# A change to a kernel

A Trainium2 kernel in Tile for eight cores. Each change is traced through the code before it is run; then its result is given, and at the end why.

## The inputs

From the reference program:

~~~python
D_MODEL = 1024
BATCH = 1
SEQ = 256
DEPTH = 2
N_META = 16
N_MIXERS = 2
POOL_WINDOWS = (2, 4, 8, 16)
N_POOL_GROUPS = len(POOL_WINDOWS)
POOL_GROUP = D_MODEL // N_POOL_GROUPS
DIFF_HEAD_DIM = 64
DIFF_HEADS = D_MODEL // (2 * DIFF_HEAD_DIM)
D_FF = 256 * ((8 * D_MODEL // 3 + 255) // 256)
Q_BLOCK = 128
EPS = 1e-6
N_POOL_LAYERS = (DEPTH + 1) // 2
N_ATTN_LAYERS = DEPTH // 2
kernel_name = 'hybrid_pool_diffattn_macaron'
_drawn_inputs = setup_float32
def setup_float32(seed: int = 0) -> dict:
    key = jax.random.key(0)
    ks = jax.random.split(key, 20)
    f32 = jnp.float32
    nrm = lambda k, s, sc: jax.random.normal(k, s, f32) * sc
    gain = lambda k, s: 1.0 + 0.02 * jax.random.normal(k, s, f32)
    NP, NA = N_POOL_LAYERS, N_ATTN_LAYERS
    return {
        'x': jax.random.normal(ks[0], (BATCH, SEQ, D_MODEL), f32),
        'meta_tokens': nrm(ks[1], (N_META, D_MODEL), 1.0),
        'ffn_norm_pre': gain(ks[2], (DEPTH, 2, D_MODEL)),
        'ffn_norm_post': gain(ks[3], (DEPTH, 2, D_MODEL)),
        'ffn_w1': nrm(ks[4], (DEPTH, 2, D_MODEL, D_FF), D_MODEL ** -0.5),
        'ffn_w3': nrm(ks[5], (DEPTH, 2, D_MODEL, D_FF), D_MODEL ** -0.5),
        'ffn_w2': nrm(ks[6], (DEPTH, 2, D_FF, D_MODEL), D_FF ** -0.5),
        'mix_norm_pre': gain(ks[7], (DEPTH, D_MODEL)),
        'mix_norm_post': gain(ks[8], (DEPTH, D_MODEL)),
        'pool_w': nrm(ks[9], (NP, N_POOL_GROUPS, POOL_GROUP, POOL_GROUP), POOL_GROUP ** -0.5),
        'pool_b': nrm(ks[10], (NP, N_POOL_GROUPS, POOL_GROUP), 0.01),
        'pool_scale': 1.0 + 0.1 * jax.random.normal(ks[11], (NP, D_MODEL), f32),
        'attn_w_qkv': nrm(ks[12], (NA, D_MODEL, 3 * D_MODEL), D_MODEL ** -0.5),
        'attn_w_o': nrm(ks[13], (NA, D_MODEL, D_MODEL), D_MODEL ** -0.5),
        'attn_lambda_q1': nrm(ks[14], (NA, DIFF_HEAD_DIM), 0.1),
        'attn_lambda_k1': nrm(ks[15], (NA, DIFF_HEAD_DIM), 0.1),
        'attn_lambda_q2': nrm(ks[16], (NA, DIFF_HEAD_DIM), 0.1),
        'attn_lambda_k2': nrm(ks[17], (NA, DIFF_HEAD_DIM), 0.1),
        'attn_subln': gain(ks[18], (NA, 2 * DIFF_HEAD_DIM)),
    }
def setup_float32(seed=0):
    import zlib
    import numpy as np
    out = dict(_drawn_inputs(seed))
    spreads = {}
    factors = {'ffn_norm_post': 3.119,
     'attn_lambda_q1': 200.0,
     'attn_subln': 200.0,
     'mix_norm_pre': 3.01,
     'mix_norm_post': 3.499}
    for name, (base, spread) in spreads.items():
        noise = np.random.default_rng([zlib.crc32(name.encode()), seed]).standard_normal(out[name].shape)
        drawn = base * np.exp(spread * noise) if base else spread * noise
        out[name] = __import__('jax').numpy.asarray(drawn.astype(out[name].dtype))
    for name, factor in factors.items():
        out[name] = (out[name] * factor).astype(out[name].dtype)
    return out
def setup_inputs():
    return {k: jnp.asarray(v).astype(jnp.bfloat16) for k, v in setup_float32(0).items()}
~~~

## The kernel

This version passes the check below. Lines that stand in the diff are not repeated here, as marked.

~~~python
import math
import concourse.bass as bass
from concourse import mybir
BF = mybir.dt.bfloat16
FP = mybir.dt.float32
HF = mybir.dt.float16
I32 = mybir.dt.int32
ALU = mybir.AluOpType
ACTF = mybir.ActivationFunctionType
AX = mybir.AxisListType
D = 1024
FF = 352
MT = (128, 128, 96)
EPS = 1e-6
HALO = 15
W_OF = (18, 16)
T0_OF = (0, 144)
LAM_INIT = 0.8 - 0.6 * math.exp(-0.3)
PRE, POST, MPRE, MPOST, PB, PS, SUB = 0, 32, 64, 80, 96, 104, 112
WINS = (2, 4, 8, 16)
def input_shard_spec():
    c8 = ("core_a", "core_b", "hbm")
    return {
        "ffn_w1": (None, None, None, c8),
        "ffn_w3": (None, None, None, c8),
        "ffn_w2": (None, None, c8, None),
        "attn_w_o": (None, c8, None),
    }
def kernel(tc, ins, outs):
    nc = tc.nc
    G8 = [list(range(8))]
    out = outs[0]
    nc.scalar.preload_act_table_set("natural_log_exp_and_others")
    with tc.sbuf_pool(name="cst", bufs=1) as cst, tc.sbuf_pool(
        name="wts", bufs=1
    ) as wts, tc.sbuf_pool(name="xch", bufs=1) as xch, tc.sbuf_pool(
        name="wrk", bufs=2
    ) as wrk, tc.psum_pool(name="ps", bufs=2) as ps, tc.tile_pool(
        name="dr", bufs=1, space=bass.MemoryType.DRAM
    ) as dr:
        x0 = wts.tile([128, D], BF, name="x0")
        x1 = wts.tile([128, D], BF, name="x1")
        xm = wts.tile([16, D], BF, name="xm")
        nc.sync.dma_start(out=x0[:], in_=ins["x"][0, 0:128, :])
        nc.scalar.dma_start(out=xm[:], in_=ins["meta_tokens"][:, :])
        vec = wts.tile([113, 128], BF, name="vec")
        nc.scalar.dma_start(out=vec[0:32, :], in_=ins["ffn_norm_pre"].rearrange("a b (t p) -> (a b t) p", p=128))
        nc.scalar.dma_start(out=vec[32:64, :], in_=ins["ffn_norm_post"].rearrange("a b (t p) -> (a b t) p", p=128))
        nc.scalar.dma_start(out=vec[64:80, :], in_=ins["mix_norm_pre"].rearrange("a (t p) -> (a t) p", p=128))
        nc.scalar.dma_start(out=vec[80:96, :], in_=ins["mix_norm_post"].rearrange("a (t p) -> (a t) p", p=128))
        nc.scalar.dma_start(out=vec[96:104, :], in_=ins["pool_b"].rearrange("a g (t p) -> (a g t) p", p=128))
        nc.scalar.dma_start(out=vec[104:112, :], in_=ins["pool_scale"].rearrange("a (t p) -> (a t) p", p=128))
        nc.scalar.dma_start(out=vec[112:113, :], in_=ins["attn_subln"][:, :])
        nc.scalar.dma_start(out=x1[:], in_=ins["x"][0, 128:256, :])
        pbr = wts.tile([1, D], BF, name="pbr")
        nc.scalar.dma_start(out=pbr[:], in_=ins["pool_b"].rearrange("a g p -> a (g p)"))
        lamv = wts.tile([1, 4, 64], BF, name="lamv")
        for i, nm in enumerate(("q1", "k1", "q2", "k2")):
            nc.scalar.dma_start(out=lamv[:, i, :], in_=ins["attn_lambda_" + nm][:, :])
# ... lines 60 to 68 stand in the diff
            for wt, st in ((w1, s1), (w3, s3)):
                for k in range(0, 8, 2):
                    pending.append((wt[:, k : k + 2, :], st[:, k : k + 2, :]))
            for m, ms in enumerate(MT):
                pending.append((w2[0:ms, m, :], s2[m * 128 : m * 128 + ms, :]))
            W1[i, j], W3[i, j], W2[i, j] = w1, w3, w2
        def pump(after=None, n=1):
            for _ in range(n):
                if not pending:
                    return
                o, i = pending.pop(0)
                d = nc.sync.dma_start(out=o, in_=i)
                if after is not None:
                    tc.add_manual_dep(d.ins, after.ins.name, mybir.DependencyInfo(mybir.DependencyClass.Sync, mybir.DependencyReason.DATA), reason="load pacing")
        load_ffn(0, 0)
        pump(n=11)
        pw = wts.tile([128, 8, 256], BF, name="pw")
        pending.append((pw[:], ins["pool_w"][0].rearrange("g (c p) d -> p (g c) d", p=128)))
        load_ffn(0, 1)
        load_ffn(1, 0)
        wqkv = wts.tile([128, 8, 3, 128], BF, name="wqkv")
        pid_s = nc.sync.partition_id()
        sq = ins["attn_w_qkv"][0].rearrange("(k p) f -> p k f", p=128)
        for n in range(3):
            for k in (0, 4):
                pending.append((wqkv[:, k : k + 4, n, :], sq[:, k : k + 4, bass.ds(pid_s * 128 + n * 1024, 128)]))
        wo = wts.tile([128, D], BF, name="wo")
        pending.append((wo[:], ins["attn_w_o"][0]))
        load_ffn(1, 1)
        o1024 = cst.tile([128, 128], BF, name="o1024")
        nc.vector.memset(o1024[:], 1.0 / 1024)
        ones_f = cst.tile([128, 296], FP, name="ones_f")
        nc.vector.memset(ones_f[:], 1.0)
        idf = cst.tile([128, 128], FP, name="idf")
        nc.gpsimd.affine_select(out=idf[:], in_=ones_f[:, 0:128], pattern=[[-1, 128]], compare_op=ALU.is_equal, fill=0.0, base=0, channel_multiplier=1)
        id_h = cst.tile([128, 128], HF, name="id_h")
        nc.vector.tensor_copy(id_h[:], idf[:])
        id_b = cst.tile([128, 128], BF, name="id_b")
        nc.vector.tensor_copy(id_b[:], idf[:])
        band = cst.tile([128, 296], BF, name="band")
# ... lines 109 to 115 stand in the diff
        nc.vector.memset(zer[:], 0.0)
        tri = cst.tile([128, 64], FP, name="tri")
        for c in range(2):
            s = slice(c * 64, c * 64 + 64)
            nc.gpsimd.affine_select(out=tri[s, :], in_=zer[s, :], pattern=[[-1, 64]], compare_op=ALU.is_ge, fill=-1e30, base=0, channel_multiplier=1)
        stk = cst.tile([128, 64], FP, name="stk")
        nc.vector.tensor_add(stk[:], idf[:, 0:64], idf[:, 64:128])
        iot = cst.tile([128, 144], FP, name="iot")
        nc.gpsimd.iota(iot[:], pattern=[[1, 144]], base=1, channel_multiplier=0, allow_small_or_imprecise_dtypes=True)
        pid = nc.vector.partition_id()
        sel = {}
        for nm, g, base in (("am", 0, 0), ("a0", 0, 16), ("b0", 1, 16), ("b1", 1, 144)):
            w = W_OF[g] + HALO
            K = T0_OF[g] - HALO - base
            t = cst.tile([128, w], BF, name="sel_" + nm)
            nc.vector.tensor_copy(t[:], band[:, bass.ds(pid * W_OF[g] + (31 + K), w)])
            sel[nm] = t
        cntA = cst.tile([128, 18], FP, name="cntA")
        nc.vector.tensor_copy(cntA[:], iot[:, bass.ds(pid * 18, 18)])
        invA = cst.tile([128, 4, 18], FP, name="invA")
        for i, w in enumerate(WINS):
            nc.vector.tensor_scalar(invA[:, i, :], cntA[:], float(w), None, ALU.min)
        nc.vector.reciprocal(invA[:], invA[:])
        vps = ps.tile([128, 113], BF, name="vps", tag="S", bufs=1)
        nc.tensor.transpose(vps[:], vec[:], id_b[0:113, 0:113])
        gv = cst.tile([128, 113], FP, name="gv")
        nc.vector.tensor_copy(gv[:], vps[:])
        nc.vector.tensor_scalar(gv[:, 32:64], gv[:, 32:64], 0.5, None, ALU.mult)
        nc.vector.tensor_scalar(gv[:, 112:113], gv[:, 112:113], 1.0 - LAM_INIT, None, ALU.mult)
        psg = cst.tile([128, 8], FP, name="psg")
        nc.vector.tensor_mul(psg[:], gv[:, PS : PS + 8], gv[:, MPOST : MPOST + 8])
        oneb = cst.tile([1, 32], BF, name="oneb")
        nc.vector.memset(oneb[:], 1.0)
        epst = cst.tile([128, 1], FP, name="epst")
        nc.vector.memset(epst[:], EPS)
        def gb(col, w):
            return gv[:, col : col + 8].unsqueeze(2).to_broadcast([128, 8, w])
        lp = cst.tile([1, 2, 64], FP, name="lp")
        nc.vector.tensor_mul(lp[:], lamv[:, 0:3:2, :], lamv[:, 1:4:2, :])
        ld = cst.tile([1, 2], FP, name="ld")
        nc.vector.tensor_reduce(ld[:], lp[:], AX.X, ALU.add)
        le = cst.tile([1, 2], FP, name="le")
        nc.scalar.activation(le[:], ld[:], ACTF.Exp)
        l1 = cst.tile([1, 1], FP, name="l1")
        nc.vector.tensor_sub(l1[:], le[:, 1:2], le[:, 0:1])
        nl = cst.tile([1, 1], FP, name="nl")
        nc.vector.tensor_scalar(nl[:], l1[:], -LAM_INIT, None, ALU.add)
        lps = ps.tile([128, 1], FP, name="lps", tag="S", bufs=1)
        nc.tensor.matmul(lps[:], ones_f[0:1, 0:128], nl[:], start=True, stop=True)
        sgn = cst.tile([128, 1], FP, name="sgn")
        nc.vector.memset(sgn[0:64, :], 1.0)
        nc.vector.tensor_copy(sgn[64:128, :], lps[64:128, :])
        def rsqrt(x, shape, tag, scale=1.0):
            l = wrk.tile(shape, FP, name="rs_l", tag=tag + "l")
            r = wrk.tile(shape, FP, name="rs_r", tag=tag + "r")
            nc.scalar.activation(l[:], x, ACTF.Ln, bias=epst[0 : shape[0], :], scale=scale)
            nc.scalar.activation(r[:], l[:], ACTF.Exp, scale=-0.5)
            return r
        h = {}
        def own(g):
            w = W_OF[g] + HALO
            hp = ps.tile([128, 8, w], FP, name="hp", tag="F", bufs=1)
            srcs = ((xm, sel["am"], 16), (x0, sel["a0"], 128)) if g == 0 else ((x0, sel["b0"], 128), (x1, sel["b1"], 128))
            for ft in range(8):
                for n, (xt, st, k) in enumerate(srcs):
                    nc.tensor.matmul(hp[:, ft, :], xt[0:k, ft * 128 : ft * 128 + 128], st[0:k, :], start=(n == 0), stop=(n == 1))
            ht = xch.tile([128, 8, w], FP, name=f"h0_{g}")
            nc.vector.tensor_copy(ht[:], hp[:])
            h[g] = ht
        hnT = {}
        def first(g):
            n = 8 * W_OF[g]
# ... lines 188 to 200 stand in the diff
            hnT[g] = t
        def hn_k(g, kt):
            t = hnT[g]
            if len(t.shape) == 3:
                return t[:, kt, :]
            return t[:, :, kt, :]
        hid_all = xch.tile([128, 3, HALO + 272], BF, name="hid_all")
        nc.vector.memset(hid_all[:, :, 0:HALO], 0.0)
        NSEM = 22
        cnt = [0]
        bufs = {}
        shared = []
        for st in range(5):
            for g in range(2):
                w = W_OF[g] + (HALO if st == 0 else 0)
                r = xch.tile([128, 8, 8, w], BF, name=f"a2r_{st}{g}")
                bufs["r", st, g] = r
                shared.append(r[:])
        for st in range(4):
            for g in range(2):
                w = W_OF[g]
                bufs["m", st, g] = xch.tile([128, 8, w], HF, name=f"agm_{st}{g}")
                e = xch.tile([128, 8, 8, w], HF, name=f"age_{st}{g}")
                bufs["e", st, g] = e
                shared.append(e[:])
        for g in range(2):
            bufs["m", 4, g] = xch.tile([W_OF[g], D], BF, name=f"fim_{g}")
            e = dr.tile([8 * W_OF[g], D], BF, name=f"fie_{g}")
            bufs["e", 4, g] = e
            shared.append(e[:])
        with tc.collective(replica_groups=G8, shared_outs=shared, sems=NSEM) as cc:
            sems = list(cc.sems)
            def a2a(st, g):
                s, r = bufs["s", st, g], bufs["r", st, g]
                sem = sems.pop()
                inc = cc.remote_dma_broadcast_einops(
                    r[:].rearrange("p r t w -> p r (t w)"),
                    s[:].rearrange("p r t w -> p r (t w)"),
                    remote_sem=sem,
                    rearrange="R p S f -> S p R f",
                )
                cc.wait_inc(sem, inc, acquire=[r[:]])
            def ag(st, g):
                m, e = bufs["m", st, g], bufs["e", st, g]
                sem = sems.pop()
                if st < 4:
                    mi = m[:].rearrange("p t w -> p (t w)")
                    eo = e[:].rearrange("p r t w -> p r (t w)")
                    pat = "R p f -> S p R f"
                else:
                    mi, eo = m[:], e[:]
                    pat = "R p f -> S (R p) f"
                inc = cc.remote_dma_broadcast_einops(eo, mi, remote_sem=sem, repeat=pat)
                cc.wait_inc(sem, inc, acquire=[e[:]])
            def down(st, g, mts, lhs, rhs, ncol, halo):
                w = W_OF[g]
# ... lines 257 to 268 stand in the diff
                                lhs(mi, f0 + f),
                                rhs(mi),
                                start=(mi == 0 and f == 0),
# ... lines 272 to 313 stand in the diff
                if st == 0:
# ... lines 315 to 389 stand in the diff
                else:
                    for n in range(4):
                        nc.vector.scalar_tensor_tensor(df[:, 2 * n : 2 * n + 2, :], srcs[n], 1.0 / WINS[n], hp[:, 2 * n : 2 * n + 2, HALO:], ALU.mult, ALU.subtract)
                Y = ps.tile([128, 8, w], FP, name="Y", tag="F", bufs=1)
                for q in range(4):
                    for dt_ in range(2):
                        t = 2 * q + dt_
# ... lines 397 to 410 stand in the diff
            KT = ((0, 72), (72, 72), (144, 128))
            VT = (vA[:, 0, :], vA[:, 1, :], vB[:])
            qz = xch.tile([128, 4, 128], HF, name="qz")
            nc.gpsimd.memset(qz[:], 0.0)
            def attn(g):
                st = 3
# ... lines 417 to 441 stand in the diff
                    nc.vector.tensor_copy(vA[:], vp[0:72, :, :])
# ... lines 443 to 455 stand in the diff
                    E = wrk.tile([128, 272], BF, name="E", tag="E")
                    sm = wrk.tile([128, 1], FP, name="sm", tag="sm")
                    nc.scalar.activation(E[:, 0:nk], S[:, 0:nk], ACTF.Exp, bias=nm[:], accum_out=sm[:])
                    rc = wrk.tile([128, 1], FP, name="rc", tag="rc")
# ... lines 460 to 476 stand in the diff
                oN = wrk.tile([128, 144], BF, name="oN", tag="oN")
# ... lines 478 to 492 stand in the diff
                ag(4, g)
                e = bufs["e", 4, g]
                if g == 0:
# ... lines 496 to 522 stand in the diff
~~~

## The check

Each version is built for the chip and then run in the instruction-level simulator with its race detector on. The run must end, and the outputs must be finite and agree with the reference within bounds. A version can fail by a data race, a semaphore race, a deadlock, NaN or inf, wrong values, a read of memory that it has not written, or a refusal by the build. The simulator fills memory that was never written with NaN and refuses most reads of bytes that still belong to an earlier tile. Tile gives a tile its slot at its first write; tiles of one tag take their slots in the order in which the code first writes them, while other ready work may be reordered; a deadlock over slots is found when the kernel is built.

## Change 1, to the kernel above

~~~diff
--- before.py
+++ after.py
@@ -60,9 +60,9 @@
         W1, W3, W2 = {}, {}, {}
         pending = []
         def load_ffn(i, j):
-            w1 = wts.tile([128, 8, FF], BF, name=f"w1_{i}{j}")
-            w3 = wts.tile([128, 8, FF], BF, name=f"w3_{i}{j}")
-            w2 = wts.tile([128, 3, D], BF, name=f"w2_{i}{j}")
+            w1 = wts.tile([128, 8, FF], BF, name=f"w1_{i}{j}", tag="w1", bufs=3)
+            w3 = wts.tile([128, 8, FF], BF, name=f"w3_{i}{j}", tag="w3", bufs=3)
+            w2 = wts.tile([128, 3, D], BF, name=f"w2_{i}{j}", tag="w2", bufs=3)
             s1 = ins["ffn_w1"][i, j].rearrange("(k p) f -> p k f", p=128)
             s3 = ins["ffn_w3"][i, j].rearrange("(k p) f -> p k f", p=128)
             s2 = ins["ffn_w2"][i, j]
@@ -109,7 +109,7 @@
         nc.gpsimd.affine_select(out=band[:], in_=ones_f[:], pattern=[[-1, 296]], compare_op=ALU.is_equal, fill=0.0, base=31, channel_multiplier=1)
         o128 = cst.tile([128, 128], BF, name="o128")
         nc.vector.memset(o128[:], 1.0 / 128)
-        warm = ps.tile([128, 128], FP, name="warm", tag="O")
+        warm = ps.tile([128, 128], FP, name="warm", tag="O", bufs=3)
         for _ in range(44):
             nc.tensor.matmul(warm[:], o1024[:], o1024[:], start=True, stop=True)
         zer = cst.tile([128, 64], FP, name="zer")
@@ -188,13 +188,13 @@
             t = xch.tile([128, 8, n], HF, name=f"hn0_{g}")
             parts = ((xm, 16, 0), (x0, 128, 16)) if g == 0 else ((x1, 128, 0),)
             for xt, k, off in parts:
-                junk = wrk.tile([128, D], BF, name="junk", tag="P")
+                junk = wrk.tile([128, D], BF, name="junk", tag="junk", bufs=1)
                 ss = wrk.tile([128, 1], FP, name="ss", tag="ss")
                 nc.scalar.activation(junk[0:k, :], xt[0:k, :], ACTF.Square, accum_out=ss[0:k, :])
                 r = rsqrt(ss[0:k, :], [k, 1], f"n1_{k}", 1.0 / D)
-                xn = wrk.tile([128, D], HF, name="xn", tag="a2s")
+                xn = wrk.tile([128, D], HF, name="xn", tag="xn", bufs=1)
                 nc.vector.tensor_scalar(xn[0:k, :], xt[0:k, :], r[:, 0:1], None, ALU.mult)
-                tp = ps.tile([128, 8, k], HF, name="tp", tag="U")
+                tp = ps.tile([128, 8, k], HF, name="tp", tag="UV", bufs=3)
                 for ft in range(8):
                     nc.tensor.transpose(tp[:, ft, :], xn[0:k, ft * 128 : ft * 128 + 128], id_h[0:k, 0:k])
                 nc.vector.tensor_mul(t[:, :, off : off + k], tp[:], gb(PRE, k))
@@ -257,12 +257,13 @@
                 if halo:
                     s = xch.tile([128, 8, 8, w + HALO], BF, name=f"a2s0_{g}")
                 else:
-                    s = wrk.tile([128, 8, 8, w], BF, name="a2s", tag="a2s")
+                    s = wrk.tile([128, 8, 8, w], BF, name="a2s", tag=f"a2s{g}", bufs=1)
                 bufs["s", st, g] = s
-                for ci, (f0, nf) in enumerate(((0, 3), (3, 3), (6, 2))):
-                    op = ps.tile([128, 3, 160], FP, name="op", tag="O")
-                    nm = len(mts)
-                    for mi, ksz in enumerate(mts):
+                chunks = ((0, 3), (3, 3), (6, 2))
+                ops = [ps.tile([128, 3, 160], FP, name="op", tag="O", bufs=3) for _ in chunks]
+                nm = len(mts)
+                for mi, ksz in enumerate(mts):
+                    for op, (f0, nf) in zip(ops, chunks):
                         for f in range(nf):
                             nc.tensor.matmul(
                                 op[:, f, 0:ncol],
@@ -272,42 +273,18 @@
                                 stop=(mi == nm - 1),
                                 skip_group_check=True,
                             )
-                    def cp(f, o, i):
-                        if ci == 1 or (ci == 2 and f == 1):
-                            nc.vector.tensor_copy(o, i)
-                        else:
-                            nc.scalar.copy(o, i)
-                    for f in range(nf):
-                        if not halo:
-                            break
-                        cp(
-                            f,
-                            s[:, :, f0 + f, HALO : HALO + w],
-                            op[:, f, HALO : HALO + 8 * w].rearrange("p (d j) -> p d j", d=8),
-                        )
-                        cp(
-                            f,
-                            s[:, :, f0 + f, 0:HALO],
-                            op[:, f, 0 : 8 * w].rearrange("p (d j) -> p d j", d=8)[:, :, 0:HALO],
-                        )
-                    if not halo:
-                        for fa, fb in ((0, nf),) if ci < 2 else ((0, 1), (1, 2)):
-                            cp(
-                                fa,
-                                s[:, :, f0 + fa : f0 + fb, :].rearrange("p d f j -> p f d j"),
-                                op[:, fa:fb, 0 : 8 * w].rearrange("p f (d j) -> p f d j", d=8),
-                            )
+                    if mi == nm - 2:
+                        yield 0.6 * (nm - 1), 0.0
+                for ci, (op, (f0, nf)) in enumerate(zip(ops, chunks)):
+                    cp = nc.vector.tensor_copy if ci == 1 else nc.scalar.copy
+                    so = s[:, :, f0 : f0 + nf, :].rearrange("p d f j -> p f d j")
+                    h0 = HALO if halo else 0
+                    cp(so[:, :, :, h0 : h0 + w], op[:, 0:nf, h0 : h0 + 8 * w].rearrange("p f (d j) -> p f d j", d=8))
+                    if halo:
+                        cp2 = nc.scalar.copy if ci == 1 else nc.vector.tensor_copy
+                        cp2(so[:, :, :, 0:HALO], op[:, 0:nf, 0 : 8 * w].rearrange("p f (d j) -> p f d j", d=8)[:, :, :, 0:HALO])
                 a2a(st, g)
-            def silu(u, ms, n):
-                a = wrk.tile([128, 144], FP, name="sl_a", tag="sl_a")[0:ms, 0:n]
-                e = wrk.tile([128, 144], FP, name="sl_e", tag="sl_e")[0:ms, 0:n]
-                nc.scalar.activation(a, u, ACTF.Abs)
-                nc.scalar.activation(e, a, ACTF.Exp, scale=-1.0)
-                nc.scalar.activation(a, e, ACTF.Ln, bias=1.0)
-                nc.vector.scalar_tensor_tensor(e, u, 0.0, a, ALU.min, ALU.subtract)
-                nc.scalar.activation(a, e, ACTF.Exp)
-                nc.vector.tensor_mul(e, a, u)
-                return e
+                yield 0.6, 3.6 if halo else 2.4
             def ffn(st, g, i, j):
                 w1, w3, w2 = W1[i, j], W3[i, j], W2[i, j]
                 n = 8 * W_OF[g]
@@ -315,75 +292,85 @@
                     hid = hid_all
                     off = HALO + T0_OF[g]
                 else:
-                    hid = wrk.tile([128, 3, 144], BF, name="hid", tag="hid")
+                    hid = wrk.tile([128, 3, 144], BF, name="hid", tag=f"hid{g}", bufs=1)
                     off = 0
-                u = ps.tile([128, 3, 144], FP, name="u", tag="U")
-                v = ps.tile([128, 3, 144], FP, name="v", tag="V")
-                for wt, pt in ((w1, u), (w3, v)):
-                    for m, ms in enumerate(MT):
+                for m, ms in enumerate(MT):
+                    uv = ps.tile([128, 2, 144], FP, name="uv", tag="UV", bufs=3)
+                    for x, wt in enumerate((w1, w3)):
                         for k in range(8):
-                            last = nc.tensor.matmul(pt[0:ms, m, 0:n], wt[:, k, m * 128 : m * 128 + ms], hn_k(g, k), start=(k == 0), stop=(k == 7))
+                            last = nc.tensor.matmul(uv[0:ms, x, 0:n], wt[:, k, m * 128 : m * 128 + ms], hn_k(g, k), start=(k == 0), stop=(k == 7))
                         pump(last)
-                for m, ms in enumerate(MT):
-                    su = silu(u[0:ms, m, 0:n], ms, n)
-                    nc.vector.tensor_mul(hid[0:ms, m, off : off + n], su, v[0:ms, m, 0:n])
+                    u, v = uv[0:ms, 0, 0:n], uv[0:ms, 1, 0:n]
+                    c = wrk.tile([128, 144], FP, name="sl_c", tag=f"sl_c{g}")[0:ms, 0:n]
+                    p = wrk.tile([128, 144], FP, name="sl_p", tag=f"sl_p{g}")[0:ms, 0:n]
+                    nc.vector.tensor_scalar(c, u, -42.0, None, ALU.max)
+                    nc.scalar.activation(c, c, ACTF.Exp, scale=-1.0)
+                    nc.vector.tensor_mul(p, u, v)
+                    nc.scalar.activation(c, c, ACTF.Ln, bias=1.0)
+                    nc.scalar.activation(c, c, ACTF.Exp, scale=-1.0)
+                    nc.vector.tensor_mul(hid[0:ms, m, off : off + n], c, p)
+                    yield 1.18, 0.0
                 halo = st == 0
                 c0 = off - HALO if halo else 0
                 ncol = n + HALO if halo else n
-                down(st, g, MT, lambda mi, ft: w2[0 : MT[mi], mi, ft * 128 : ft * 128 + 128], lambda mi: hid[0 : MT[mi], mi, c0 : c0 + ncol], ncol, halo)
+                yield from down(st, g, MT, lambda mi, ft: w2[0 : MT[mi], mi, ft * 128 : ft * 128 + 128], lambda mi: hid[0 : MT[mi], mi, c0 : c0 + ncol], ncol, halo)
             def gather_sum(st, g, ident):
                 r = bufs["r", st, g]
                 w = r.shape[3]
                 F = ps.tile([128, 8, w], FP, name="F", tag="F", bufs=1)
                 for s in range(8):
                     nc.tensor.matmul(F[:].rearrange("p t w -> p (t w)"), ident[:], r[:, s, :, :].rearrange("p t w -> p (t w)"), start=(s == 0), stop=(s == 7))
+                yield 0.6, 0.25
                 return F
-            def mean_sq(t, w):
-                P = wrk.tile([128, 8, w], BF, name="P", tag="P")
+            def mean_sq(g, t, w):
+                P = wrk.tile([128, 8, w], BF, name="P", tag=f"P{g}", bufs=1)
                 nc.scalar.activation(P[:], t, ACTF.Square)
                 S = ps.tile([128, w], FP, name="S", tag="S", bufs=1)
                 for ft in range(8):
                     nc.tensor.matmul(S[:], o1024[:], P[:, ft, :], start=(ft == 0), stop=(ft == 7))
-                return rsqrt(S[:], [128, w], "nw")
+                r = rsqrt(S[:], [128, w], f"nw{g}")
+                yield 0.25, 0.7
+                return r
             def bc(r, w):
                 return r[:].unsqueeze(1).to_broadcast([128, 8, w])
-            def update(F, Fg_of, hcur, w):
-                r1 = mean_sq(F, w)
-                Fg = wrk.tile([128, 8, w], FP, name="Fg", tag="Fg")
+            def update(g, F, Fg_of, hcur, w):
+                r1 = yield from mean_sq(g, F, w)
+                Fg = wrk.tile([128, 8, w], FP, name="Fg", tag=f"Fg{g}", bufs=1)
                 nc.vector.tensor_mul(Fg[:], *Fg_of)
                 cnt[0] += 1
                 hn_ = xch.tile([128, 8, w], FP, name=f"hnew{cnt[0]}")
                 nc.vector.tensor_mul(Fg[:], Fg[:], bc(r1, w))
                 nc.vector.tensor_add(hn_[:], Fg[:], hcur)
                 return hn_
-            def norm(o, hcur, gpre, w):
-                r2 = mean_sq(hcur, w)
-                t = wrk.tile([128, 8, w], FP, name="apn", tag="apn")
+            def norm(g, o, hcur, gpre, w):
+                r2 = yield from mean_sq(g, hcur, w)
+                t = wrk.tile([128, 8, w], FP, name="apn", tag=f"apn{g}", bufs=1)
                 nc.vector.tensor_mul(t[:], hcur, gb(gpre, w))
                 nc.vector.tensor_mul(o, t[:], bc(r2, w))
             def send_norm(st, g, gpre):
-                norm(bufs["m", st, g][:], h[g][:], gpre, W_OF[g])
+                yield from norm(g, bufs["m", st, g][:], h[g][:], gpre, W_OF[g])
                 ag(st, g)
                 hnT[g] = bufs["e", st, g]
+                yield 0.0, 2.0
             def mid_pool(g):
                 w = W_OF[g]
                 wh = w + HALO
-                F = gather_sum(0, g, id_b)
-                h1 = update(F[:], (F[:], gb(POST + 0, wh)), h[g][:], wh)
-                hp = wrk.tile([128, 8, wh], FP, name="hp_n", tag="hp_n")
-                norm(hp[:], h1[:], MPRE + 0, wh)
-                a2 = wrk.tile([128, 8, wh - 1], FP, name="pa2", tag="pa2")
-                a4 = wrk.tile([128, 6, wh - 3], FP, name="pa4", tag="pa4")
-                a8 = wrk.tile([128, 4, wh - 7], FP, name="pa8", tag="pa8")
-                a16 = wrk.tile([128, 2, w], FP, name="pa16", tag="pa16")
+                F = yield from gather_sum(0, g, id_b)
+                h1 = yield from update(g, F[:], (F[:], gb(POST + 0, wh)), h[g][:], wh)
+                hp = wrk.tile([128, 8, wh], FP, name="hp_n", tag="hp_n", bufs=1)
+                yield from norm(g, hp[:], h1[:], MPRE + 0, wh)
+                a2 = wrk.tile([128, 8, wh - 1], FP, name="pa2", tag="pa2", bufs=1)
+                a4 = wrk.tile([128, 6, wh - 3], FP, name="pa4", tag="pa4", bufs=1)
+                a8 = wrk.tile([128, 4, wh - 7], FP, name="pa8", tag="pa8", bufs=1)
+                a16 = wrk.tile([128, 2, w], FP, name="pa16", tag="pa16", bufs=1)
                 nc.vector.tensor_add(a2[:], hp[:, :, 1:], hp[:, :, 0 : wh - 1])
                 nc.vector.tensor_add(a4[:], a2[:, 2:8, 2:], a2[:, 2:8, 0 : wh - 3])
                 nc.vector.tensor_add(a8[:], a4[:, 2:6, 4:], a4[:, 2:6, 0 : wh - 7])
                 nc.vector.tensor_add(a16[:], a8[:, 2:4, 8:], a8[:, 2:4, 0:w])
                 srcs = (a2[:, 0:2, 14 : 14 + w], a4[:, 0:2, 12 : 12 + w], a8[:, 0:2, 8 : 8 + w], a16[:])
-                df = wrk.tile([128, 8, w], HF, name="df", tag="df")
+                df = wrk.tile([128, 8, w], HF, name="df", tag="df", bufs=1)
                 if g == 0:
-                    pd = wrk.tile([128, 8, w], FP, name="pd", tag="pd")
+                    pd = wrk.tile([128, 8, w], FP, name="pd", tag="pd", bufs=1)
                     for n in range(4):
                         nc.vector.tensor_mul(pd[:, 2 * n : 2 * n + 2, :], srcs[n], invA[:, n, :].unsqueeze(1).to_broadcast([128, 2, w]))
                     nc.vector.tensor_sub(df[:], pd[:], hp[:, :, HALO:])
@@ -397,14 +384,15 @@
                         nc.tensor.matmul(Y[:, t, :], pbr[:, t * 128 : t * 128 + 128], oneb[:, 0:w], start=True, stop=False)
                         for ct in range(2):
                             nc.tensor.matmul(Y[:, t, :], pw[:, 2 * q + ct, dt_ * 128 : dt_ * 128 + 128], df[:, 2 * q + ct, :], start=False, stop=(ct == 1))
-                m = wrk.tile([128, 8, w], FP, name="pm", tag="pm")
+                yield 1.5, 0.3
+                m = wrk.tile([128, 8, w], FP, name="pm", tag="pm", bufs=1)
                 nc.vector.tensor_mul(m[:], Y[:], gb(PS, w))
-                h[g] = update(m[:], (Y[:], psg[:].unsqueeze(2).to_broadcast([128, 8, w])), h1[:, :, HALO:], w)
-                send_norm(0, g, PRE + 8)
+                h[g] = yield from update(g, m[:], (Y[:], psg[:].unsqueeze(2).to_broadcast([128, 8, w])), h1[:, :, HALO:], w)
+                yield from send_norm(0, g, PRE + 8)
             def mid(st, g, ident, gpost, gpre):
-                F = gather_sum(st, g, ident)
-                h[g] = update(F[:], (F[:], gb(gpost, W_OF[g])), h[g][:], W_OF[g])
-                send_norm(st, g, gpre)
+                F = yield from gather_sum(st, g, ident)
+                h[g] = yield from update(g, F[:], (F[:], gb(gpost, W_OF[g])), h[g][:], W_OF[g])
+                yield from send_norm(st, g, gpre)
             kT = xch.tile([128, 272], HF, name="kT")
             vA = xch.tile([72, 2, 128], BF, name="vA")
             vB = xch.tile([128, 128], BF, name="vB")
@@ -417,25 +405,34 @@
                 w = W_OF[g]
                 n = 8 * w
                 t0 = T0_OF[g]
-                qp = ps.tile([128, 144], FP, name="qp", tag="U")
-                kp = ps.tile([128, 144], FP, name="kp", tag="V")
-                for k in range(8):
-                    nc.tensor.matmul(qp[:, 0:n], wqkv[:, k, 0, :], hn_k(g, k), start=(k == 0), stop=(k == 7))
-                for k in range(8):
-                    nc.tensor.matmul(kp[:, 0:n], wqkv[:, k, 1, :], hn_k(g, k), start=(k == 0), stop=(k == 7))
+                pr = []
+                for x in range(3):
+                    pt = ps.tile([128, 144], FP, name="qkv", tag="UV", bufs=3)
+                    for k in range(8):
+                        last = nc.tensor.matmul(pt[:, 0:n], wqkv[:, k, x, :], hn_k(g, k), start=(k == 0), stop=(k == 7))
+                        if k % 4 == 3:
+                            pump(last)
+                    pr.append(pt)
+                qp, kp, vtp = pr
                 q0 = 16 if g == 0 else 0
+                for a in (0, 64):
+                    nc.scalar.activation(
+                        qz[a : a + 64, 2 * g : 2 * g + 2, a : a + 64],
+                        qp[a : a + 64, q0 : q0 + 128].rearrange("p (z q) -> p z q", z=2),
+                        ACTF.Copy,
+                        scale=0.125,
+                    )
+                nc.vector.tensor_copy(kT[:, t0 : t0 + n], kp[:, 0:n])
+                vts = wrk.tile([128, 144], BF, name="vts", tag="vts")
+                nc.vector.tensor_copy(vts[:, 0:n], vtp[:, 0:n])
+                yield 1.8, 0.0
+                Ss = []
                 for qt in range(2):
-                    zi = 2 * g + qt
-                    c0 = q0 + qt * 64
-                    nc.scalar.activation(qz[0:64, zi, 0:64], qp[0:64, c0 : c0 + 64], ACTF.Copy, scale=0.125)
-                    nc.scalar.activation(qz[64:128, zi, 64:128], qp[64:128, c0 : c0 + 64], ACTF.Copy, scale=0.125)
-                nc.vector.tensor_copy(kT[:, t0 : t0 + n], kp[:, 0:n])
-                vtp = ps.tile([128, 144], FP, name="vtp", tag="U")
-                for k in range(8):
-                    nc.tensor.matmul(vtp[:, 0:n], wqkv[:, k, 2, :], hn_k(g, k), start=(k == 0), stop=(k == 7))
-                vts = wrk.tile([128, 144], BF, name="vts", tag="vts")
-                nc.scalar.copy(vts[:, 0:n], vtp[:, 0:n])
-                vp = ps.tile([128, 2, 128], BF, name="vp", tag="O")
+                    nk = t0 + q0 + qt * 64 + 64
+                    S = ps.tile([128, 272], FP, name="Sc", tag="UV", bufs=3)
+                    nc.tensor.matmul(S[:, 0:nk], qz[:, 2 * g + qt, :], kT[:, 0:nk], start=True, stop=True)
+                    Ss.append(S)
+                vp = ps.tile([128, 2, 128], BF, name="vp", tag="O", bufs=3)
                 if g == 0:
                     for q in range(2):
                         nc.tensor.transpose(vp[0:72, q, :], vts[:, q * 72 : q * 72 + 72], id_b[:])
@@ -443,13 +440,10 @@
                 else:
                     nc.tensor.transpose(vp[:, 0, :], vts[:, 0:128], id_b[:])
                     nc.vector.tensor_copy(vB[:], vp[:, 0, :])
-                oT = ps.tile([128, 128], FP, name="oT", tag="F", bufs=1)
-                for qt in range(2):
-                    zi = 2 * g + qt
+                Es, Ds = [], []
+                for qt, S in enumerate(Ss):
                     a0 = t0 + q0 + qt * 64
                     nk = a0 + 64
-                    S = ps.tile([128, 272], FP, name="Sc", tag="V")
-                    nc.tensor.matmul(S[:, 0:nk], qz[:, zi, :], kT[:, 0:nk], start=True, stop=True)
                     nc.vector.tensor_add(S[:, a0:nk], S[:, a0:nk], tri[:])
                     nm = wrk.tile([128, 1], FP, name="nm", tag="nm")
                     nc.vector.tensor_reduce(nm[:], S[:, 0:nk], AX.X, ALU.max, negate=True)
@@ -460,17 +454,33 @@
                     nc.vector.reciprocal(rc[:], sm[:])
                     Dg = wrk.tile([128, 64], BF, name="Dg", tag="Dg")
                     nc.vector.tensor_scalar(Dg[:], stk[:], rc[:], sgn[:], ALU.mult, ALU.mult)
-                    kts = [(b, min(sz, nk - b), VT[i]) for i, (b, sz) in enumerate(KT) if b < nk]
-                    aT = ps.tile([128, 3, 64], FP, name="aT", tag="O")
+                    Es.append(E)
+                    Ds.append(Dg)
+                yield 0.5, 1.8
+                oT = ps.tile([128, 128], FP, name="oT", tag="F", bufs=1)
+                kts = [
+                    [(b, min(sz, t0 + q0 + qt * 64 + 64 - b), VT[i]) for i, (b, sz) in enumerate(KT) if b < t0 + q0 + qt * 64 + 64]
+                    for qt in range(2)
+                ]
+                aTs = []
+                for qt in range(2):
+                    aT = ps.tile([128, 3, 64], FP, name="aT", tag="O", bufs=3)
+                    for i, (b, sz, _) in enumerate(kts[qt]):
+                        nc.tensor.matmul(aT[0:sz, i, :], Es[qt][:, b : b + sz], Ds[qt][:], start=True, stop=True)
+                    aTs.append(aT)
+                aSs = []
+                for qt in range(2):
                     aS = wrk.tile([128, 3, 64], BF, name="aS", tag="aS")
-                    for i, (b, sz, _) in enumerate(kts):
-                        nc.tensor.matmul(aT[0:sz, i, :], E[:, b : b + sz], Dg[:], start=True, stop=True)
-                    for i, (b, sz, _) in enumerate(kts):
-                        nc.scalar.copy(aS[0:sz, i, :], aT[0:sz, i, :])
-                    for i, (b, sz, vt) in enumerate(kts):
-                        nc.tensor.matmul(oT[:, qt * 64 : qt * 64 + 64], vt[0:sz, :], aS[0:sz, i, :], start=(i == 0), stop=(i == len(kts) - 1))
+                    for i, (b, sz, _) in enumerate(kts[qt]):
+                        (nc.scalar.copy if qt else nc.vector.tensor_copy)(aS[0:sz, i, :], aTs[qt][0:sz, i, :])
+                    aSs.append(aS)
+                yield 0.4, 0.5
+                for qt in range(2):
+                    for i, (b, sz, vt) in enumerate(kts[qt]):
+                        nc.tensor.matmul(oT[:, qt * 64 : qt * 64 + 64], vt[0:sz, :], aSs[qt][0:sz, i, :], start=(i == 0), stop=(i == len(kts[qt]) - 1))
                 sqo = wrk.tile([128, 128], BF, name="sqo", tag="sqo")
                 nc.scalar.activation(sqo[:], oT[:], ACTF.Square)
+                yield 0.3, 0.25
                 So = ps.tile([128, 128], FP, name="So", tag="S", bufs=1)
                 nc.tensor.matmul(So[:], o128[:], sqo[:], start=True, stop=True)
                 ro = rsqrt(So[:], [128, 128], "nwo")
@@ -478,15 +488,17 @@
                 if q0:
                     nc.vector.memset(oN[:, 0:q0], 0.0)
                 nc.vector.scalar_tensor_tensor(oN[:, q0 : q0 + 128], oT[:], gv[:, SUB : SUB + 1], ro[:], ALU.mult, ALU.mult)
-                down(3, g, (128,), lambda mi, ft: wo[:, ft * 128 : ft * 128 + 128], lambda mi: oN[:, 0:n], n, False)
+                yield 0.1, 0.8
+                yield from down(3, g, (128,), lambda mi, ft: wo[:, ft * 128 : ft * 128 + 128], lambda mi: oN[:, 0:n], n, False)
             def final(g):
                 w = W_OF[g]
-                F = gather_sum(4, g, id_b)
-                hh = update(F[:], (F[:], gb(POST + 24, w)), h[g][:], w)
+                F = yield from gather_sum(4, g, id_b)
+                hh = yield from update(g, F[:], (F[:], gb(POST + 24, w)), h[g][:], w)
                 hb = wrk.tile([128, 8, w], BF, name="hb", tag="hb")
                 nc.vector.tensor_copy(hb[:], hh[:])
                 m = bufs["m", 4, g]
-                tp = ps.tile([w, 8, 128], BF, name="ftp", tag="U")
+                yield 0.0, 0.3
+                tp = ps.tile([w, 8, 128], BF, name="ftp", tag="UV", bufs=3)
                 for ft in range(8):
                     nc.tensor.transpose(tp[:, ft, :], hb[:, ft, :], id_b[:])
                 nc.vector.tensor_copy(m[:].rearrange("p (t f) -> p t f", t=8), tp[:])
@@ -496,27 +508,32 @@
                     nc.sync.dma_start(out=out[0, 0:128, :], in_=e[16:144, :])
                 else:
                     nc.sync.dma_start(out=out[0, 128:256, :], in_=e[:])
+            def group(g):
+                yield from ffn(0, g, 0, 0)
+                yield from mid_pool(g)
+                yield from ffn(1, g, 0, 1)
+                yield from mid(1, g, id_b, POST + 8, PRE + 16)
+                yield from ffn(2, g, 1, 0)
+                yield from mid(2, g, id_b, POST + 16, MPRE + 8)
+                yield from attn(g)
+                yield from mid(3, g, id_b, MPOST + 8, PRE + 24)
+                yield from ffn(4, g, 1, 1)
+                yield from final(g)
             for g in range(2):
                 first(g)
             for g in range(2):
                 own(g)
-            for g in range(2):
-                ffn(0, g, 0, 0)
-            for g in range(2):
-                mid_pool(g)
-            for g in range(2):
-                ffn(1, g, 0, 1)
-            for g in range(2):
-                mid(1, g, id_b, POST + 8, PRE + 16)
-            for g in range(2):
-                ffn(2, g, 1, 0)
-            for g in range(2):
-                mid(2, g, id_b, POST + 16, MPRE + 8)
-            for g in range(2):
-                attn(g)
-            for g in range(2):
-                mid(3, g, id_b, MPOST + 8, PRE + 24)
-            for g in range(2):
-                ffn(4, g, 1, 1)
-            for g in range(2):
-                final(g)
+            live = {0: group(0), 1: group(1)}
+            ready = {0: 0.0, 1: 0.05}
+            pe = 0.0
+            with tc.manual_schedule(engines={mybir.EngineType.PE}):
+                while live:
+                    g = min(live, key=lambda x: (max(ready[x], pe), ready[x]))
+                    t = max(ready[g], pe)
+                    try:
+                        c, lat = next(live[g])
+                    except StopIteration:
+                        del live[g]
+                        continue
+                    pe = t + c
+                    ready[g] = pe + lat
~~~

### Trace

1. Hunks in order.
 - `load_ffn`: the three weight tiles get tags `w1`, `w3`, `w2`, each `bufs=3`, for four loads.
 - `warm`: tag `O` gets `bufs=3`.
 - `first`: `junk` and `xn` get their own tags, `tp` goes to PSUM tag `UV` with three slots.
 - `down`: becomes a generator; three `op` tiles are held together in tag `O`, the `mi` loop is outermost, with a yield before the last `mi`; the evacuation copies are merged.
 - `ffn`: `uv` per row block in `UV`, a new silu, and a yield per block.
 - `gather_sum`, `mean_sq`, `update`, `norm`, `mid_pool`, `mid`: generators with per-group or single-slot tags.
 - `attn`: three projections and two score tiles in `UV`, pumps added, phases split by yields.
 - `final`: `ftp` in `UV`.
 - driver: `group(g)` generators interleaved by a time model, inside `tc.manual_schedule(engines={mybir.EngineType.PE})`.

2. PSUM room. Tags: `O` 3, `UV` 3, `F` 1, `S` 1, eight banks. The largest tiles are `op` at 3*160*4 = 1920 bytes, `tp` at 8*128*2 = 2048, `ftp` at 2048, `uv` at 1152, `Sc` at 1088, `F` at 8*33*4 = 1056. Each fits a 2 KiB bank, and the Trainium skill's PSUM page gives eight such banks. This closes.

3. Weight slots. Does `w1_11` ever wait on something later than itself? After `pump(n=11)` the pending list is: pw (1), W01 (2-12), W10 (13-23), wqkv (24-29), wo (30), W11 (31-41). Each `ffn` pumps 6 (three blocks times two matrices). Two calls of stage 0 give 12, of stage 1 give 24, of stage 2 give 36; each `attn` adds 6, so 41 is reached in the first `attn`. W11's first write is traced in stage 2, after every reader of W00 in `ffn(0, ...)` and its `down`, provided stage 0 has been traced for both groups by then. Only three weight sets precede it, so the fourth waits for an older set whose readers stand earlier. No cycle comes from these slots.

4. silu. c = max(u, -42); exp(-c) is at most e^42, about 1.7e18, finite in fp32; ln(1 + e) then exp(-...) gives sigmoid(u). p = u*v is one `tensor_mul` with both inputs in PSUM: `u` and `v` are slices of `uv`. Is that legal? The skill's PSUM page says a VectorE instruction may take at most one tensor input from PSUM: given two, trn2 reads the second as zeros without an error. `nc.vector.tensor_mul(p, u, v)` has both `uv[0:ms, 0, 0:n]` and `uv[0:ms, 1, 0:n]`. The removed code had `su` in SBUF and `v` in PSUM. So on the chip p would be zero; whether the builder refuses it or the simulator models it is not shown by the printed lines. This is a fault to be ranked.

5. `down` and its slots. The tile list is `ops = [ps.tile(...tag="O", bufs=3) for _ in chunks]`. With MT, nm = 3. In trip mi = 0 the first matmul of each `op` takes a slot: three slots, all of `O`. Trip mi = 1 accumulates, then `if mi == nm - 2: yield 1.2, 0.0`. Trip mi = 2 and the copies that read `op` are traced only when the same generator is resumed. Can the other group begin its own `down` in that gap?

6. Driver run by hand, from ready = {0: 0.0, 1: 0.05}, pe = 0; the key is (max(ready, pe), ready).
 - g0 block 0: pe = 1.18, ready0 = 1.18. Then g0's key is (1.18, 1.18), g1's (1.18, 0.05): g1.
 - g1 block 0: pe = 2.36. g0 block 1: 3.54. g1 block 1: 4.72. g0 block 2: 5.90. g1 block 2: 7.08, ready1 = 7.08.
 - Keys (7.08, 5.90) and (7.08, 7.08): g0 enters `down`, mi = 0 and 1; pe = 8.28, ready0 = 8.28.
 - Keys (8.28, 8.28) for g0 and (8.28, 7.08) for g1: g1 is chosen and enters its `down` with mi = 0.
 So g1's three `op` tiles are first written while g0 still has its mi = 2 matmuls and all its copies untraced.

7. What frees a slot for g1's first `op`? Only the release of a g0 `op`, which needs g0's mi = 2 matmul on PE and then the copy out of it. Those matmuls are traced after g1's mi = 0 and mi = 1 matmuls. PE is the engine named in `manual_schedule`, whose evident purpose is to keep PE in the traced order. With that order, g1's first `op` matmul stands in front of g0's last trip on PE, waits for a slot, and the slot waits for g0's last trip. The `warm` tile takes no part: it was finished long before. A cycle over the three `O` slots follows, in the first stage. If PE could still be reordered, g0's trip would overtake and the cycle would vanish; the body of `manual_schedule` is not printed.

8. `F` has one slot across yields. After `gather_sum` of g0, the readers of F are the Square and `tensor_mul(Fg[:], *Fg_of)`; neither needs g0's later `S` matmul, so a g1 gather ahead of it on PE still gets the slot. For `oT`, the `oN` read needs `ro`, which needs the later `So` matmul; a g1 write of tag `F` traced between would be a second cycle, dependent on the timing of later stages, not traced further.

9. Buffers and semaphores. `a2s{g}` with one slot is read by the remote send of one stage and rewritten in a later one; Tile tracks that reader. The sends number 5 + 5 per group, 20 in all, under NSEM = 22, one semaphore each. The pump inside `attn` uses `last`, a PE instruction already traced. These close.

10. Weighing. The two-PSUM-input `tensor_mul` threatens a refusal or wrong values, but the slot cycle over `O` arises on the fixed order the driver computes, at g1's first `down`, and is found while the kernel is scheduled, before any value is compared. A build check on the `tensor_mul` operands could come earlier, but no printed line shows one. The forecast is a deadlock, with wrong values or a refusal as the next candidates.

Verdict before the run: it deadlocks (chance of passing: 13 in 100).

### Result

The version was refused by the build.

~~~text
AssertionError: tensor_tensor: in0 and in1 cannot both be in PSUM; an instruction reads at most one non-scalar input from PSUM (copy one to SBUF first)
~~~

## Trying a fix

Step 4 found this. `in0` and `in1` of the message are `u` and `v`, both slices of the PSUM tile `uv`, in `nc.vector.tensor_mul(p, u, v)`. Multiplying the SBUF sigmoid `c` by `u`, then `p` by `v`, leaves one PSUM input each.

~~~diff
--- before.py
+++ after.py
@@ -306,8 +306,8 @@
                     nc.vector.tensor_scalar(c, u, -42.0, None, ALU.max)
                     nc.scalar.activation(c, c, ACTF.Exp, scale=-1.0)
-                    nc.vector.tensor_mul(p, u, v)
                     nc.scalar.activation(c, c, ACTF.Ln, bias=1.0)
                     nc.scalar.activation(c, c, ACTF.Exp, scale=-1.0)
-                    nc.vector.tensor_mul(hid[0:ms, m, off : off + n], c, p)
+                    nc.vector.tensor_mul(p, c, u)
+                    nc.vector.tensor_mul(hid[0:ms, m, off : off + n], p, v)
                     yield 1.18, 0.0
                 halo = st == 0
~~~

Both products now read one SBUF and one PSUM tensor, and the other printed two-tensor VectorE lines already do. No tile is added; `uv` is held slightly longer, but its readers need no later matmul. The refusal may have hidden the cycle of steps 5 to 7: three `O` slots held by one group across a yield while the other group enters `down`, with PE in traced order. That makes a deadlock more likely than a pass. Chance of passing: 22 in 100.

The patched version deadlocked.

~~~text
concourse.bass_interp.DeadlockException: Deadlock detected!
Tile op_600 (needed by I-603, InstMatmult from kernel.py::268) is waiting for a slot of tag 'O' of pool 'ps' (bufs=3); all of that tag's slots are held by op_580, op_581, op_582.
If the tiles on a line above must be live at the same time, raise bufs= for their tag or give some of them another tag.
Core 0, ins I-604, InstMatmult from kernel.py::268 deadlocked waiting for instruction I-603, InstMatmult from kernel.py::268 to start in instruction I-604
Core 0, ins I-605, InstMatmult from kernel.py::268 deadlocked waiting for instruction I-603, InstMatmult from kernel.py::268 to start in instruction I-605
Core 0, ins I-608, InstMatmult from kernel.py::268 deadlocked waiting for instruction I-606, InstMatmult from kernels/tile_own_3
~~~

### A second try, on top of the first

The refusal is gone; the run shows the fault it hid, steps 5 to 7. `op_580`, `op_581` and `op_582` are one group's `ops`, held when `down` reaches `if mi == nm - 2: yield`. The driver then enters the other group's `down`, whose `op_600` needs a fourth slot of `O` (bufs=3) at matmul I-603. PE follows the trace, so the first group's last trip, which must precede the copies that free a slot, stands behind I-603. The message is cut at its end. PSUM has no spare bank, so three `op` tiles must be filled and copied without that yield; its PE cost moves to the last one. Step 8 names the same slip: `oT` holds the one `F` slot across `yield 0.3, 0.25`, before the `So` matmul that its last reader needs.

~~~diff
--- before.py
+++ after.py
@@ -274,6 +274,4 @@
                                 skip_group_check=True,
                             )
-                    if mi == nm - 2:
-                        yield 0.6 * (nm - 1), 0.0
                 for ci, (op, (f0, nf)) in enumerate(zip(ops, chunks)):
                     cp = nc.vector.tensor_copy if ci == 1 else nc.scalar.copy
@@ -285,5 +283,5 @@
                         cp2(so[:, :, :, 0:HALO], op[:, 0:nf, 0 : 8 * w].rearrange("p f (d j) -> p f d j", d=8)[:, :, :, 0:HALO])
                 a2a(st, g)
-                yield 0.6, 3.6 if halo else 2.4
+                yield 0.6 * nm, 3.6 if halo else 2.4
             def ffn(st, g, i, j):
                 w1, w3, w2 = W1[i, j], W3[i, j], W2[i, j]
@@ -481,5 +479,4 @@
                 sqo = wrk.tile([128, 128], BF, name="sqo", tag="sqo")
                 nc.scalar.activation(sqo[:], oT[:], ACTF.Square)
-                yield 0.3, 0.25
                 So = ps.tile([128, 128], FP, name="So", tag="S", bufs=1)
                 nc.tensor.matmul(So[:], o128[:], sqo[:], start=True, stop=True)
@@ -489,5 +486,5 @@
                     nc.vector.memset(oN[:, 0:q0], 0.0)
                 nc.vector.scalar_tensor_tensor(oN[:, q0 : q0 + 128], oT[:], gv[:, SUB : SUB + 1], ro[:], ALU.mult, ALU.mult)
-                yield 0.1, 0.8
+                yield 0.4, 0.8
                 yield from down(3, g, (128,), lambda mi, ft: wo[:, ft * 128 : ft * 128 + 128], lambda mi: oN[:, 0:n], n, False)
             def final(g):
~~~

No PSUM tile now stays live across a yield while its release needs a later PE instruction: `F` and `Y` are read by Square and multiplies alone. `E`, `Dg` and `aS` cross yields in two slots, but group 0 takes every segment first, so its matmuls free them first; this also puts its `kT` and `vA` before group 1's reads. The 41 pending loads stay ahead of their readers. SBUF room and the merged copies are the remaining risks. Chance of passing: 80 in 100.

The patched version passed the check.

The pass confirms that no cycle over `O` is left; the patched version was not run on a chip. It cures both faults found by the runs and gives up the handover to the other group inside `down`. Dropping `oT`'s yield gives up another; no run tested that alone. The first try says that the other two-tensor VectorE lines "already do" read one SBUF and one PSUM tensor. That is false: `nc.vector.tensor_mul(Fg[:], Fg[:], bc(r1, w))` has no PSUM input, which the rule allows.

## Why change 1 failed

The deciding operand rule is on the Trainium skill's PSUM page: a VectorE instruction takes at most one tensor input from PSUM. The removed `silu` kept it by putting `su` in SBUF before the product with `v`.

For slots, a tile held across a handover must not need, for its release, an instruction that its engine, when kept in traced order, meets after another write waiting for that slot. The removed `down` copied each `op` with no handover in between.

On a chip. The build refuses this version, so no program exists and nothing reaches a chip.

The trace in hindsight. Step 4 quoted the right line and the right rule, and then left the result open: "whether the builder refuses it or the simulator models it is not shown". Step 10 ranked it below the slot cycle. An operand rule can be checked as the instruction is built, while a slot deadlock needs the instructions to be traced and then scheduled. The driver in step 6 itself puts g0's block 0, with this `tensor_mul`, before any `down`.

Steps 5 to 7 hold: once the operands were mended, the next run stopped on the cycle over `O` that they describe, so PE was indeed kept in traced order. For step 8, the patched version removes the yield between the Square that reads `oT` and the `So` matmul. No run kept that yield with the `O` cycle gone, so whether it would have deadlocked is not settled. Step 3's count of 41 pending loads and step 9's 20 sends are right.

To carry over. When a change merges two PSUM tiles or rewrites an elementwise formula, list the memory of both inputs of every `tensor_mul`; two in PSUM break a rule of one instruction, which is met before any deadlock over slots. Then check each tile held across a yield: its release must not need an instruction that stands, on an engine kept in traced order, behind one that waits for that slot. A later instruction alone is no fault: `E` and `Dg` are released by matmuls traced after a yield, and the patched version passed.
